# A change to a kernel

A Trainium2 kernel in raw Bass. Each change is traced through the code before it is run; then its result is given, and at the end why.

## The inputs

From the reference program:

~~~python
D_MODEL = 1024
BATCH = 1
SEQ = 256
DEPTH = 2
D_FF = 2816
CHUNK = 128
A_GROUPS = 8
A_GROUP_DIM = 128
A_WIDTH = A_GROUPS * A_GROUP_DIM
B_HEAD_DIM = 64
B_WIDTH = D_MODEL
B_HEADS = B_WIDTH // B_HEAD_DIM
DECAY_LORA = 64
AAA_LORA = 64
MV_LORA = 32
GATE_WIDTH = 2 * D_MODEL
SHIFT_WIDTH_FIRST = 3 * B_WIDTH + DECAY_LORA + AAA_LORA
SHIFT_WIDTH_REST = SHIFT_WIDTH_FIRST + MV_LORA
IN_WIDTH_FIRST = GATE_WIDTH + 2 * A_WIDTH + SHIFT_WIDTH_FIRST
IN_WIDTH_REST = GATE_WIDTH + 2 * A_WIDTH + SHIFT_WIDTH_REST
NORM_EPS = 1e-6
LN_EPS = 1e-5
GN_EPS = 64e-5
_first_inputs = first_inputs
_narrow_inputs = first_inputs
GRID_W = 64
CTX_LEN = 256
N_MIXERS = 3
HEAD_DIM = 64
ROPE_BASE = 10000.0
ROPE_PAIRS_PER_AXIS = HEAD_DIM // 4
Q_BLOCK = 128
NEG_INF = -1e30
DIFF_HEADS = D_MODEL // (2 * HEAD_DIM)
NA_HEADS = D_MODEL // HEAD_DIM
NA_KH_MAX = 8
NA_KW = 16
SWA_HEADS = D_MODEL // HEAD_DIM
SWA_KV_HEADS = SWA_HEADS // 4
SWA_WINDOW = 128
CONV_W = 3
def setup_inputs(seed=0):
    out = dict(first_inputs(seed))
    for name, value in second_inputs(seed + 1).items():
        if name != "x":
            out[name + "_2"] = value
    return out
def setup_inputs(seed=0):
    import zlib
    import numpy as np
    out = dict(_drawn_inputs(seed))
    spreads = {}
    factors = {'ada_b_2': 2.918,
     'norm_mix_2': 5.543,
     'ffn_conv_b_2': 7.887,
     'a_subln_2': 5.155,
     'b_rpb_2': 4.207}
    for name, (base, spread) in spreads.items():
        noise = np.random.default_rng([zlib.crc32(name.encode()), seed]).standard_normal(out[name].shape)
        drawn = base * np.exp(spread * noise) if base else spread * noise
        out[name] = __import__('jax').numpy.asarray(drawn.astype(out[name].dtype))
    for name, factor in factors.items():
        out[name] = (out[name] * factor).astype(out[name].dtype)
    return out
~~~

## The kernel

This version passes the check below. Parts that the changes do not touch are left out, as marked.

~~~python
from contextlib import ExitStack, contextmanager
import numpy as np
import concourse.bass as bass
from concourse import mybir
F32 = mybir.dt.float32
F32R = mybir.dt.float32r
ACT = mybir.ActivationFunctionType
ALU = mybir.AluOpType
AX = mybir.AxisListType
P = 128
D = 1024
T = 256
# ... lines 13 to 16 left out
LORA = 64
MV = 32
CHUNK = 64
HEADS = 16
HD = 64
# ... lines 22 to 30 left out
C_GRAM = 640
C_LEVEL = C_GRAM + 256
C_PAIR_T = C_LEVEL + 5 * CHUNK
C_ID64 = C_PAIR_T + CHUNK
C_CHUNK = C_ID64 + CHUNK
C_SEL = C_CHUNK + 2
NCONST = C_SEL + 8
def constants():
    a = np.arange(P)
    row, col = a[:, None], a[None, :]
    same = row // CHUNK == col // CHUNK
    i, j = a[:, None] % CHUNK, np.arange(CHUNK)[None, :]
# ... lines 43 to 49 left out
    for n in range(6):
        m = (i >> (n + 1) == j >> (n + 1)) & (i >> n & 1 == 1) & (j >> n & 1 == 0)
        if n:
            out[:, C_LEVEL + CHUNK * (n - 1):C_LEVEL + CHUNK * n] = m | (i == j)
    out[:, C_PAIR_T:C_PAIR_T + CHUNK] = ((j >> 1 == i >> 1) & (j & 1 == 1) & (i & 1 == 0)) | (i == j)
    out[:, C_ID64:C_ID64 + CHUNK] = i == j
    for c in range(2):
        out[:, C_CHUNK + c] = (a // CHUNK == c) * np.float32(-DECAY)
# ... lines 58 to 81 left out
    plan, at = {}, 0
# ... lines 83 to 118 left out
def turned_after(l):
    order = projections(l)
    out = [[] for _ in order]
    for j, (s, part, half) in enumerate(order):
# ... lines 123 to 128 left out
        self.base, self.local, self.i, self.per = {}, {}, None, {}
    def next(self, view, k=1):
        if self.i is None:
            self.base[view] = self.base.get(view, 0) + k
            return self.base[view]
        self.local[view] = self.local.get(view, 0) + k
        return self.i * self.per[view] + (self.base.get(view, 0) + self.local[view])
# ... lines 136 to 144 left out
def build(nc, wstream, wada, vecs, cols, consts, x_in, ctx_in, mus, lora, lort, wst, convw, cc, lam,
          toe, rope, out, mod_scr, vfirst_scr):
    ctx = ExitStack()
    with ctx:
        top = nc.sbuf_base
        base = (top + 63) // 64 * 64
        place = {"at": base}
        def sb(name, shape, dt=F32, at=None):
            size = 4 * int(np.prod(shape[1:]))
            if at is None:
                at = place["at"]
                place["at"] += (size + 31) // 32 * 32
# ... lines 157 to 159 left out
        VSIG, VF = (sb(n, [P, NT, D], at=base + 4 * UNIT * k) for k, n in enumerate(("VSIG", "VF")))
        ring = place["at"]
# ... lines 162 to 166 left out
        K_ = sb("K_", [P, NCONST])
# ... lines 168 to 178 left out
        arena = ring + (place["at"] - ring + 511) // 512 * 512
# ... lines 180 to 188 left out
        R, K, V = ar("R", 0, [P, NT, D]), ar("K", 8, [P, NT, D]), ar("V", 16, [P, NT, D])
# ... lines 190 to 200 left out
        GTT = ar("GTT", 77, [CHUNK, P])
        CC_IN, CC = ar("CC_IN", 93, [P, 2 * KT]), ar("CC", 93.5, [P, 2 * KT])
        ABTS = ar("ABT0", 64, [P, 4, 4, P]), ar("ABT1", 80, [P, 4, 4, P])
        LG = ar("LG", 72, [P, 8, 256])
        XX, TM = ar("XX", 40, [P, 8, 2, CHUNK]), ar("TM", 44, [P, 8, CHUNK])
        PM, U = ar("PM", 46, [P, 2, 4, CHUNK]), ar("U", 48, [P, 2, 4, CHUNK])
        S, SG, ST_NEW = (ar(n, at, [P, 4, CHUNK]) for n, at in (("S", 50), ("SG", 52), ("ST_NEW", 53)))
        VA, UA = ar("VA", 8, [P, NT, D]), ar("UA", 16, [P, NT, D])
        MERG, GATE_A, GATE_B = (ar(n, at, [P, NT, D]) for n, at in (("MERG", 24), ("GATE_A", 32), ("GATE_B", 40)))
        WST = ar("WST", 48, [P, 8, P])
        SQ = ar("SQ", 56, [P, NT, D])
        XC = ar("XC", 0, [P, NT, D])
        QTX, QTC = ar("QTX", 8, [P, KT, T]), ar("QTC", 16, [P, KT, T])
        KTT = ar("KTT", 24, [P, KT, 2 * T])
        VV = ar("VV", 40, [P, 4, D])
        PR, PRB = ar("PR", 76, [P, 2, 2, 512]), ar("PRB", 72, [P, 2, 2, 512])
        AT = ar("AT", 84, [P, 2, 512])
        SC = ar("SC", 0, [P, 2, 2, 512])
        BIAS = ar("BIAS", 16, [P, 7, T])
        ROPE = ar("ROPE", 76, [P, 2, NT, 64])
        LAMB = ar("LAMB", 92, [P, 4, HD])
        QK = ar("QK", 64, [P, 512])
        SQH = ar("SQH", 72, [P, 2, 512])
        RB = ar("RB", 62, [P, 2, T])
        JUNK = ar("JUNK", 52, [P, D])
        DIAG = ar("DIAG", 60, [P, NT, P])
        RB_X, DIAG_X = ar("RB_X", 8, [P, T]), ar("DIAG_X", 9, [P, NT, P])
        US = ar("US", 52, [P, 2, NT, 512])
        CV = ar("CV", 76, [P, 2, 4, T])
        HV = ar("HV", 84, [P, 2, 2, T])
        CW = ar("CW", 88, [P, 4, 2 * FT])
        ACC = [ctx.enter_context(nc.psum_tensor(f"ACC{i}", [P, NT, 512], F32)) for i in range(2)]
        TPP = ctx.enter_context(nc.psum_tensor("TP", [P, 2, 512], F32))
        TP = [TPP[:, i, :] for i in range(2)]
        MM = ctx.enter_context(nc.psum_tensor("MM", [P, 2, 512], F32))
        M = [MM[:, i, :] for i in range(2)]
# ... lines 237 to 243 stand in the diff
                 "tf_ready", "hi_feat", "feat_ready", "xn_ready", "ss_ready", "rs_ready", "sil_ready",
                 "hid_ready", "bc_free", "phase_done", "p_ready", "mix_done", "shift0", "shift1", "zero_ready",
                 "mu_land", "mu_rest", "lora_tanh", "lora_tr", "sig_ready", "vsig_ready", "asig_ready",
                 "gn_done", "r_done", "bonus_ready", "merge_done", "res_ready", "x_half", "sq_ready", "sq_free", "diag_ready", "norm_ready",
                 "rb_ready", "rs_pre", "cw_land", "rope_land", "exp_ready",
                 "exp_used", "param_land", "v_stored", "vf_land", "gam_ready", "turned_ready", "abt_ready",
                 "gram_ready", "lg_ready", "xt_ready", "t_ready", "tm_ready", "u_ready", "x_ready", "pp_ready",
                 "pm_even", "pm_odd", "uu_ready", "u_copied", "s_ready", "y_ready", "s_done", "y_done",
                 "s_zero", "wst_land", "va_ready", "gelu_ready", "gate_ready", "const_land", "x_land",
                 "ctx_land", "cc_land", "cc_ready", "mod_stored", "lam_ready", "lam_exp",
                 "lam_land", "q_ready", "sc_ready", "max_ready", "prob_ready", "mix_ready", "at_ready",
                 "o_ready", "o_copied", "o_free", "sc_free", "bias0", "bias1", "bias2", "bias_ready",
                 "bias_free", "u_copy", "quarter_ready", "cv_ready", "cv_conv", "sg_ready", "hv_ready", "out_ready",
                 "out_land", "half_ready"]
        sem = {n: ctx.enter_context(nc.semaphore(n)) for n in names}
        block = ctx.enter_context(nc.Block())
        def row(v):
            return vecs[v:v + 1, :].broadcast_to([P, D])
        def whole(t):
            return t[:, :, :].rearrange("p t n -> p (t n)")
        def heads(t):
            return t[:, :, :].rearrange("p t (h d) -> p (t h) d", d=HD)
        def shifted(l, n):
            if n == 1:
                return LOR[:, :, 0:SHIFT[l] - 3 * D], SHIFT[l] - 3 * D, 3 * D
            n = max(n, 1)
            half = (n - 1) % 2
            return (R, K, V)[(n - 1) // 2][:, :, 512 * half:512 * half + 512], 512, 512 * (n - 1)
# ... lines 272 to 277 stand in the diff
            return slice(at + CHUNK * (n // 2), at + CHUNK * (n // 2) + CHUNK)
        def four(t):
            return t.rearrange("p (n x) -> p n x", x=CHUNK)
        def head(g, n):
            return slice(512 * g + HD * n, 512 * g + HD * n + HD)
        EACH = [[(s, q, hp) for q in range(NT) for hp in range(8)] for s in range(2)]
        ORDER = [0, 0, 1, 0, 1] * 5 + [0] + [1] * 6
        PAIR_TURNS = [EACH[s][ORDER[:n].count(s)] for n, s in enumerate(ORDER)]
        OWN_LAST = 25
        QUADS = [n for n, turn in enumerate(PAIR_TURNS) if turn[2] % 4 == 3]
        ROOT_AT, SCALE_AT, TURN_AT = OWN_LAST + 2, OWN_LAST + 3, OWN_LAST + 4
        def head_out(s, t, k, n=1):
            if s:
                return QTC[:, k:k + n, P * t:P * t + P]
            return XN[:, t, P * k:P * k + n * P].rearrange("p (h n) -> p h n", n=P)
        def turn_column(n):
            s, q, hp = PAIR_TURNS[n]
            return 16 * s + 8 * q + hp
        def bias_rows(n, r):
            q, hp = n // 8, n % 8
            dy = 3 - (2 * q + r)
            return (BIAS[64 * r:64 * r + 64, 2 * (n % 3):2 * (n % 3) + 2, :],
                    toe[hp, :, :, dy:dy + 4, :].rearrange("q h k c -> q h (k c)"))
        def ident(n=P):
            return K_[0:n, C_ID:C_ID + n]
        def diag_of(s, first):
            return DIAG_X if first and s == 0 else DIAG
# ... lines 305 to 307 left out
        def _(eng):
# ... lines 309 to 366 left out
            for n, (t, a, b) in enumerate(((0, 0, D), (1, 0, 512), (1, 512, D))):
# ... lines 368 to 371 left out
        def _(pe):
# ... lines 373 to 377 left out
            def mm(*a, **k):
                return pe.matmul(*a, skip_group_check=True, **k)
            def unit_wide(h_hi, h_lo, part, width=512, tiles=NT, mid=None, fresh=False):
                ready = c.next("lo_ready")
                pe.wait_ge(sem["hi_ready"], ready)
                s, acc = st["u"] % SPLIT, ACC[st["b"] % 2]
                def with_hi(k):
                    w = w_hi[:, s, width * k:width * k + width]
                    for t in range(tiles):
                        mm(acc[:, t, 0:width], h_hi[:, 4 * part + k, P * t:P * t + P], w,
                           start=part == 0 and k == 0, stop=False)
                        mm(acc[:, t, 0:width], h_lo[:, 4 * part + k, P * t:P * t + P], w, start=False, stop=False)
                def with_lo(k):
                    w = w_lo[:, s, width * k:width * k + width]
                    for t in range(tiles):
                        last = mm(acc[:, t, 0:width], h_hi[:, 4 * part + k, P * t:P * t + P], w,
# ... lines 394 to 417 left out
            def unit_across(part, fresh=False):
                ready = c.next("lo_ready")
                pe.wait_ge(sem["hi_ready"], ready)
                s, acc = st["u"] % SPLIT, ACC[st["b"] % 2]
                def with_hi(k):
                    for m in range(4):
                        at = 512 * k + P * m
                        out_ = acc[:, m // 2, T * (m % 2):T * (m % 2) + T]
                        mm(out_, w_hi[:, s, at:at + P], HA_hi[:, 4 * part + k, :],
                           start=part == 0 and k == 0 and m % 2 == 0, stop=False)
                        mm(out_, w_hi[:, s, at:at + P], HA_lo[:, 4 * part + k, :], start=False, stop=False)
                def with_lo(k):
                    for m in range(4):
                        at = 512 * k + P * m
                        last = mm(acc[:, m // 2, T * (m % 2):T * (m % 2) + T], w_lo[:, s, at:at + P],
# ... lines 433 to 455 left out
            def block_tokens(h_hi, h_lo, between):
                pe.wait_ge(sem[f"acc_free{st['b'] % 2}"], c.next(f"acc_free{st['b'] % 2}"))
                acc = ACC[st["b"] % 2]
                for t in range(NT):
                    for part in range(2):
# ... lines 461 to 463 left out
                        for k in range(4):
                            a, al = (z[:, 4 * part + k, P * t:P * t + P] for z in (h_hi, h_lo))
                            cols_ = slice(512 * k, 512 * k + 512)
                            mm(acc[:, t, :], a, w_hi[:, s, cols_], start=part == 0 and k == 0, stop=False)
                            mm(acc[:, t, :], a, w_lo[:, s, cols_], start=False, stop=False)
                            last = mm(acc[:, t, :], al, w_hi[:, s, cols_], start=False, stop=part == 1 and k == 3)
# ... lines 470 to 476 left out
            def down_part(j, k, n, tiles=range(NT)):
                s = (st["u"] + j) % SPLIT
                acc = ACC[(st["b"] + n) % 2]
                cols_ = slice(1024 * k + 512 * n, 1024 * k + 512 * n + 512)
                for t in tiles:
                    a, al = (z[:, 2 * j + k, P * t:P * t + P] for z in (FT_hi, FT_lo))
                    first, end = j == 0 and k == 0, j == FT // 2 - 1 and k == 1
                    mm(acc[:, t, :], a, w_hi[:, s, cols_], start=first, stop=False)
                    mm(acc[:, t, :], a, w_lo[:, s, cols_], start=False, stop=False)
                    last = mm(acc[:, t, :], al, w_hi[:, s, cols_], start=False, stop=end)
# ... lines 487 to 520 left out
            def turn(src, n, dst=None, k0=0):
                pe.wait_ge(sem[f"tp_free{st['tp'] % 2}"], c.next(f"tp_free{st['tp'] % 2}"))
                bank = TP[st["tp"] % 2]
# ... lines 524 to 546 left out
            def row_rates(s, first=False):
                pe.wait_ge(sem["diag_ready"], c.next("diag_ready"))
                for t in range(NT):
                    last = mm(M[s][:, P * t:P * t + P], K_[:, C_ONE:C_ONE + P], diag_of(s, first)[:, t, :],
# ... lines 551 to 578 left out
            def mixer(l):
# ... lines 580 to 585 left out
                bank = TP[st["tp"] % 2]
# ... lines 587 to 597 left out
                def up(w, part):
                    for t in range(NT):
                        pe.wait_ge(sem[f"acc_free{st['b'] % 2}"], c.next(f"acc_free{st['b'] % 2}"))
                        for n in range(2):
                            last = mm(ACC[st["b"] % 2][:, n, :], LORT[:, part, P * t:P * t + P],
# ... lines 603 to 605 left out
                def sums(t, tri):
# ... lines 607 to 609 left out
                    for n in range(2):
                        last = mm(ACC[st["b"] % 2][:, n, :], K_[:, tri:tri + P], T1[:, t, 512 * n:512 * n + 512],
# ... lines 612 to 625 left out
                for t in range(NT):
                    for q in range(KT):
                        last = mm(M[0][:, 4 * q + 2 * t:4 * q + 2 * t + 2], T1[:, t, P * q:P * q + P],
                                  K_[:, C_CHUNK:C_CHUNK + 2], start=True, stop=True)
# ... lines 630 to 638 left out
                if l:
                    pe.transpose(M[0][0:CHUNK, 0:P], GT[:, :, :, :, :].rearrange("p l w s k -> p (l w s k)"),
                                 ident()).then_inc(sem["gt_ready"], 1)
                gate_products(24)
# ... lines 643 to 651 left out
                for t in range(NT):
                    pe.wait_ge(sem[f"acc_free{st['b'] % 2}"], c.next(f"acc_free{st['b'] % 2}"))
                    for g in range(8):
                        last = mm(ACC[st["b"] % 2][:, g // 4, P * (g % 4):P * (g % 4) + P], WST[:, g, :],
# ... lines 656 to 665 left out
            def mod_units(l, a, b):
                for n in range(a, b):
                    group, k = divmod(n, 8)
                    bank = MOD_BANK[group]
                    pe.wait_ge(sem[f"ada_land{n % ADA_SLOTS}"], c.next(f"ada_land{n % ADA_SLOTS}", 16 * ada_parts(n)))
                    for j in range(4):
                        last = mm(bank[32 * j:32 * j + 32, :], CB[:, k, :],
                                  ADW[:, ada_slot(l, n), 512 * j:512 * j + 512], start=k == 0, stop=k == 7)
                    last.then_inc(sem["ada_used"], 1)
            def gate_products(n):
                a, b = st["gate"], min(st["gate"] + n, 24)
                if a == 0:
                    st["b"] += st["b"] % 2
                    pe.wait_ge(sem["acc_free0"], c.next("acc_free0"))
                    pe.wait_ge(sem["lo_ready"], c.next("lo_ready"))
                s = st["u"] % SPLIT
                for i in range(a, b):
                    k, t, m = i // 6, i // 3 % 2, i % 3
                    last = mm(ACC[0][:, t, :], (HA_hi, HA_hi, HA_lo)[m][:, k, P * t:P * t + P],
                              (w_hi, w_lo, w_hi)[m][:, s, 512 * k:512 * k + 512], start=k == 0 and m == 0, stop=False)
                if b == 24:
                    last.then_inc(sem["unit_done"], 1)
                    st["u"] += 1
                st["gate"] = b % 24
            def mod_sums(l, group):
                pe.wait_ge(sem["ada_copied"], 3 * l + group + 1)
                bank = SUM_BANK[group]
                for f in range(4):
                    at = 32 * group + 8 * f
                    last = mm(bank[:, at:at + 8], ADAS[:, group % 2, P * f:P * f + P],
                              K_[:, C_SEL:C_SEL + 8], start=True, stop=True)
                last.then_inc(sem["ada_sum"], 1)
            def turned_keys(i, p):
                g, t = divmod(i, 2)
                for n, src in enumerate((KK, R, AA, K)):
                    last = pe.transpose(TP[1 - p % 2][:, P * n:P * n + P],
                                        src[:, t, P * (4 * g + p):P * (4 * g + p) + P], ident())
                last.then_inc(sem["turned_ready"], 1)
            def wkv_parallel(l, g, t):
# ... lines 705 to 709 left out
                    pe.wait_ge(sem["ada_copied"], 3 * l + 1)
                    turned_keys(i, 0)
                    turned_keys(i, 1)
                else:
                    pe.wait_ge(sem["s_done"], c.next("s_done"))
                for p in (2, 3):
                    pe.wait_ge(sem["abt_ready"], c.next("abt_ready"))
                    turned_keys(i, p)
                for pair in range(2):
                    if pair:
                        pe.wait_ge(sem["abt_ready"], c.next("abt_ready", 2))
                        pe.wait_ge(sem["lg_ready"], c.next("lg_ready"))
                    for p in (2 * pair, 2 * pair + 1):
                        for b in range(2):
                            at = 256 * (p % 2) + P * b
                            for tok in CHUNKS:
                                for hb, of in enumerate(CHUNKS):
                                    last = mm(M[hb][tok, at:at + P].rearrange("p (a n) -> p a n", a=2),
                                              ABT[of, p, 2 + b, tok], ABT[of, p, 0:2, tok], start=True, stop=True)
                    last.then_inc(sem["gram_ready"], 1)
                    if pair == 0:
                        if i == 0:
                            pe.wait_ge(sem["exp_ready"], c.next("exp_ready", 6))
                        unit = 8 + 4 * i
                        mod_units(l, unit, unit + in_grams)
                        if i == 0:
                            mod_sums(l, 0)
                if (g, t) == (1, 0):
# ... lines 738 to 800 stand in the diff
                ABT = ABTS[i % 2]
                for ch, rows in enumerate(CHUNKS):
                    if t == 0 and ch == 0:
                        pe.wait_ge(sem["s_zero"], c.next("s_zero"))
                    if ch:
                        if i < 2:
                            mod_units(l, 11 + 4 * i, 12 + 4 * i)
                        if i == 3:
                            gate_products(3)
                        pe.wait_ge(sem["s_done"], c.next("s_done"))
                    for n in range(8):
                        of = CHUNKS[n % 2]
                        last = mm(M[n % 2][side(ch, n), place(n)], ABT[of, n // 2, 0, rows], S[of, n // 2, :],
                                  start=False, stop=True)
                    last.then_inc(sem["pp_ready"], 1)
                    for n in range(8):
                        of = CHUNKS[n % 2]
                        mm(Y_[n % 2][side(ch, n), place(n)], ABT[of, n // 2, 1, rows], S[of, n // 2, :],
                           start=False, stop=False)
                    if ch and i < 3:
                        pe.wait_ge(sem["abt_ready"], c.next("abt_ready", 0) + 1)
                    for n in range(8):
                        p, of = n // 2, CHUNKS[n % 2]
                        mm(TP[ch][of, CHUNK * p:CHUNK * p + CHUNK], K[rows, t, head(g, n)], V[rows, t, head(g, n)],
                           start=p == 0, stop=False)
                    pe.wait_ge(sem["pm_even"], c.next("pm_even"))
                    pe.wait_ge(sem["pm_odd"], c.next("pm_odd"))
                    for n in range(8):
                        half = side(ch, n)
                        last = mm(M[n % 2][rows, place(n, 256)], XX[half, n, 1, :], PM[half, n % 2, n // 2, :],
                                  start=False, stop=True)
                    last.then_inc(sem["uu_ready"], 1)
                    if i < 3:
                        if (i, ch) == (0, 0):
                            pe.wait_ge(sem["keys_ready"], c.next("keys_ready"))
                        turned_keys(i + 1, ch)
                    if i == 3:
                        gate_products(3)
                    pe.wait_ge(sem["u_copied"], c.next("u_copied"))
                    for n in range(8):
                        p, of = n // 2, CHUNKS[n % 2]
                        last = mm(TP[ch][of, CHUNK * p:CHUNK * p + CHUNK], AA[rows, t, head(g, n)], U[rows, n % 2, p, :],
                                  start=False, stop=True)
                    last.then_inc(sem["s_ready"], 1)
                    for n in range(8):
                        last = mm(Y_[n % 2][side(ch, n), place(n)], LG[rows, n, CHUNK:P], U[rows, n % 2, n // 2, :],
# ... lines 847 to 850 left out
            def project(l):
                turned = turned_after(l)
                for j, (s, _, _) in enumerate(projections(l)):
                    block_wide(*((HB_hi, HB_lo) if s else (HA_hi, HA_lo)), fresh=j in (0, 6),
                               between=first_scores if j + 1 == len(turned) else None)
                    if l and j == 0:
                        normed_features(XC, 1)
                    for _, _, (g, _) in turned[j]:
# ... lines 859 to 869 left out
            def scores(n, s, q, hp):
                keys = slice(T, 2 * T) if s else slice(0, 2 * T)
                for hb in range(2):
                    rows = slice(HD * hb, HD * hb + HD)
                    pe.wait_ge(sem["sc_free"], c.next("sc_free"))
                    mm(ACC[(n + st["z"]) % 2][:, hb, 0:keys.stop - keys.start], (QTC if s else QTX)[rows, hp, P * q:P * q + P],
                       KTT[rows, hp, keys], start=True, stop=True).then_inc(sem["sc_ready"], 1)
            def turn_probs(n, s, heads_):
                nk = 2 if s else 4
                for hb in range(heads_):
                    pe.wait_ge(sem["mix_ready"], c.next("mix_ready"))
                    pe.wait_ge(sem[f"tp_free{st['tp'] % 2}"], c.next(f"tp_free{st['tp'] % 2}"))
                    for k in range(nk):
                        last = pe.transpose(TP[st["tp"] % 2][:, P * k:P * k + P],
# ... lines 884 to 886 left out
            def values(n, s, hp, heads_):
                nk, w = 2 if s else 4, P // heads_
                pe.wait_ge(sem["o_free"], c.next("o_free"))
                for hb in range(heads_):
                    pe.wait_ge(sem["at_ready"], c.next("at_ready"))
                    for k in range(nk):
                        kt = k if s == 0 else 2 + k
                        last = mm(M[n % 2][:, w * hb:w * hb + w], AT[:, st["at"] % 2, P * k:P * k + P],
# ... lines 895 to 897 left out
            def values_across(n, hp):
                pe.wait_ge(sem["o_free"], c.next("o_free"))
                pe.wait_ge(sem["at_ready"], c.next("at_ready", 2))
                for k in range(4):
                    for hb in range(2):
                        rows = slice(HD * hb, HD * hb + HD)
                        last = mm(M[n % 2][rows, 0:P], VV[:, k, P * hp + HD * hb:P * hp + HD * hb + HD],
# ... lines 905 to 907 left out
            def head_feature(s, g):
                pe.wait_ge(sem["xn_ready"], c.next("xn_ready"))
                pe.wait_ge(sem[f"tp_free{st['tp'] % 2}"], c.next(f"tp_free{st['tp'] % 2}"))
                for k in range(2):
                    for t in range(NT):
                        last = pe.transpose(TP[st["tp"] % 2][:, (NT * k + t) * P:(NT * k + t + 1) * P],
# ... lines 914 to 987 left out
        class Side:
# ... lines 989 to 1002 left out
            def pair(self):
                self.b += 1
                return ACC[(self.b - 1) % 2]
            def bank(self):
                self.tp += 1
                return TP[(self.tp - 1) % 2]
# ... lines 1009 to 1023 left out
        def _(act):
# ... lines 1025 to 1029 left out
            def split(n):
                for _ in range(min(n, NUNITS - e.u)):
# ... lines 1032 to 1036 left out
                    act.activation(w_hi[:, s, 0:w], unit[:, 0:w], ACT.Copy).then_inc(sem["hi_ready"], 1)
# ... lines 1038 to 1067 left out
            def raw_features(late=2):
                e.skip_turns(4)
                for g in range(KT // 2):
                    act.wait_ge(sem["tf_ready"], c.next("tf_ready"))
                    act.activation(HA_hi[:, 2 * g:2 * g + 2, :].rearrange("p k n -> p (k n)"), TF[:, g % 2, :],
                                   ACT.Copy).then_inc(sem["hi_feat"], 1)
# ... lines 1074 to 1098 left out
            def feature_hi(dst, gain=None):
                act.wait_ge(sem["tp_ready"], c.next("tp_ready"))
                bank = e.bank()[:, :].rearrange("p (k n) -> p k n", n=T)
                if gain is None:
                    act.activation(dst, bank, ACT.Copy).then_inc(sem["hi_feat"], 1)
# ... lines 1104 to 1133 left out
                    modulated(0, 0, 1, (2, 3))
                    split(5)
                else:
                    split(9)
                e.skip(11, 2)
            def evacuate(dst, name, func=ACT.Identity, width=512, ahead=2):
                act.wait_ge(sem["unit_done"], e.reached())
                acc = e.pair()
                for t in range(NT):
                    last = act.activation(dst[:, t, :], acc[:, t, 0:width], func, scale=RN[:, t:t + 1])
                last.then_inc(sem[name], 1)
                act.drain().then_inc(e.acc_free(), 1)
                split(ahead)
            def cols(t, j):
                return t[:, :, 512 * j:512 * j + 512]
            def mod_copy(l, group):
                act.wait_ge(sem["ada_used"], ADA_UNITS * l + 8 * group + 8)
                act.activation(ADAS[:, group % 2, :], MOD_BANK[group][:, :], ACT.Copy).then_inc(sem["ada_copied"], 1)
            def turned(n, p):
                act.wait_ge(sem["turned_ready"], c.next("turned_ready"))
                act.activation(ABTS[n % 2][:, p, :, :].rearrange("p a n -> p (a n)"), TP[1 - p % 2][:, :], ACT.Copy) \
                    .then_inc(sem["abt_ready"], 1)
            def wkv(l, n, between=None):
                if between:
                    turned(n, 0)
                    turned(n, 1)
                    between()
                turned(n, 2)
# ... lines 1162 to 1183 stand in the diff
                for ch, rows in enumerate(CHUNKS):
                    act.wait_ge(sem["pp_ready"], c.next("pp_ready"))
                    act.activation(PM[rows, 0, :, :], four(M[0][rows, 0:256]), ACT.Copy).then_inc(sem["pm_even"], 1)
                    act.wait_ge(sem["uu_ready"], c.next("uu_ready"))
                    act.activation(U[rows, :, :, :].rearrange("p a n x -> p a (n x)"), MM[rows, :, 256:512], ACT.Copy) \
                        .then_inc(sem["u_copied"], 1)
                    if n < 3:
                        turned(n + 1, ch)
            def mixer(l):
                raw_features()
                w = SHIFT[l] - 3 * D
                split(1)
                evacuate(cols(R, 0), "p_ready", ahead=1)
                evacuate(LOR[:, :, 0:w], "p_ready", width=w)
                if l == 0:
                    act.wait_ge(sem["lam_ready"], c.next("lam_ready"))
                    act.activation(ST[:, 20:22], ST[:, 18:20], ACT.Exp).then_inc(sem["lam_exp"], 1)
                    act.wait_ge(sem["cc_land"], c.next("cc_land", 16))
                    act.activation(CC[:, :], CC_IN[:, :], ACT.Silu)
                    act.drain()
                    act.activation(CB[:, :, :].rearrange("p k (s n) -> p k s n", s=2),
                                   CC[:, :].rearrange("p (k s) -> p k s", s=2).unsqueeze(3).broadcast_to([P, KT, 2, 16]),
                                   ACT.Copy).then_inc(sem["cc_ready"], 1)
                evacuate(cols(R, 1), "p_ready")
                act.wait_ge(sem["mix_done"], c.next("mix_done", 2))
                act.activation(LOR[:, :, 0:LORA], LOR[:, :, 0:LORA], ACT.Tanh).then_inc(sem["lora_tanh"], 1)
                c.next("mix_done", 5)
                evacuate(cols(K, 0), "p_ready")
# ... lines 1212 to 1215 left out
                for part in range(2):
                    rows = slice(LORA * part, LORA * part + LORA)
                    last = act.activation(LORT[rows, part, :], bank[rows, 0:T], ACT.Copy)
                if l:
                    last = act.activation(LORT[0:MV, 2, :], bank[0:MV, T:2 * T], ACT.Copy)
                last.then_inc(sem["lora_tr"], 1)
                act.drain().then_inc(e.tp_free(), 1)
                evacuate(cols(V, 0), "p_ready", ahead=0)
                act.wait_ge(sem["kk_ready"], c.next("kk_ready"))
                act.activation(whole(AA), whole(KK), ACT.Square).then_inc(sem["ss_ready"], 1)
                evacuate(cols(V, 1), "p_ready", ahead=0)
# ... lines 1227 to 1293 left out
            def project(l):
# ... lines 1295 to 1301 left out
                turned = turned_after(l)
                for j, (s, part, half) in enumerate(projections(l)):
                    if j + 1 == len(turned):
# ... lines 1305 to 1307 left out
                    if part == V_PART:
                        act.wait_ge(sem["unit_done"], e.reached())
                        acc = e.pair()
                        act.activation(VV[:, 2 * s:2 * s + 2, 512 * half:512 * half + 512], acc[:, :, :], ACT.Copy)
                        act.drain().then_inc(e.acc_free(), 1)
                    elif s:
                        act.wait_ge(sem["unit_done"], e.reached())
                        acc = e.pair()
                        act.activation(cols(XN, half), acc[:, :, :], ACT.Copy)
# ... lines 1317 to 1320 left out
                    for which in turned[j]:
                        take_turned(*which)
                    if j + 1 < len(turned):
                        split(2 if j + 2 < len(turned) else 1)
                    if l == 0 and j in (1, 2):
                        modulated(0, 0, 0, (0, 1) if j == 1 else (2, 3))
            def take_turned(s, part, groups):
                for g in groups:
# ... lines 1329 to 1332 left out
                    act.activation(dst, bank[:, :].rearrange("p (k n) -> p k n", n=T), ACT.Copy,
# ... lines 1334 to 1338 left out
            def turned_probs(n, nk, at):
                act.wait_ge(sem["tp_ready"], c.next("tp_ready"))
                bank = e.bank()
                act.activation(AT[:, at % 2, 0:nk * P], bank[:, 0:nk * P], ACT.Copy).then_inc(sem["at_ready"], 1)
                act.drain().then_inc(e.tp_free(), 1)
            def exps(n, nk, biased):
                st0 = 8 * (n % 2)
                for hb in range(2):
                    if biased or hb == 0:
                        act.wait_ge(sem["max_ready"], c.next("max_ready"))
                    src = SC[:, n % 2, hb, :] if biased else ACC[(n + e.z) % 2][:, hb, 0:nk * P]
# ... lines 1350 to 1391 left out
            def attend():
                def high_output(n):
                    q, hp = n // 8, n % 8
                    act.wait_ge(sem["o_ready"], c.next("o_ready"))
                    act.activation(HA_hi[:, hp, P * q:P * q + P], M[n % 2][:, 0:P], ACT.Copy).then_inc(sem["hi_feat"], 1)
# ... lines 1397 to 1410 left out
            def conv_ffn(l, s):
# ... lines 1412 to 1418 left out
                def conv(b, dyn=None):
                    act.wait_ge(sem["unit_done"], e.reached())
                    acc = e.pair()
                    if dyn is None:
                        act.activation(US[:, 0, :, :], acc[:, :, :], ACT.Copy)
# ... lines 1424 to 1436 left out
                def hidden(b, dst):
                    act.wait_ge(sem["hv_ready"], c.next("hv_ready"))
                    act.activation(dst, HV[:, b % 2, :, :], ACT.Copy).then_inc(sem["hi_feat"], 1)
# ... lines 1440 to 1477 left out
        def _(dve):
# ... lines 1479 to 1641 left out
            def v_residual(t, g, steps=range(3)):
                v, first, rate = (cols(z, g)[:, t, :] for z in (V, VF, VSIG))
# ... lines 1644 to 1696 left out
            def mask(col, n, width=P):
                return K_[:, col:col + width].unsqueeze(1).broadcast_to([P, n, width])
            def mod_columns(l, group):
                dve.wait_ge(sem["ada_sum"], 3 * l + group + 1)
                sums = SUM_BANK[group][:, 32 * group:32 * group + 32] \
                    .rearrange("p (f j s) -> p f j s", f=4, j=4)
                for m in (2 * group, 2 * group + 1):
# ... lines 1704 to 1711 left out
                if group != 1:
                    w = group // 2
                    gain = (G_NMIX, G_NFFN)[w] + 8 * l
                    stt(MODS[:, l, w, :, :], MODC[:, l, 2 * w + 1, :, :], 1.0, per_head(COL[:, gain:gain + 8], KT, 2),
                        ALU.add, ALU.mult)
            def wkv(l, g, t):
                if (g, t) == (0, 0):
                    scaled_keys(1)
                if l and (g, t) == (0, 1):
                    v_residual(slice(1, 2), 0)
                    dve.drain().then_inc(sem["v_ready"], 1)
                if t == 0:
                    dve.drain()
                    dve.memset(S[:, :, :], 0.0)
                    dve.drain().then_inc(sem["s_zero"], 1)
                if (g, t) == (0, 0):
                    scaled_rest(1)
                    dve.drain().then_inc(sem["keys_ready"], 1)
                for h in range(2):
                    dve.wait_ge(sem["gram_ready"], c.next("gram_ready"))
                    for hb in range(2):
                        last = tt(LG[:, 4 * h + hb:4 * h + 4:2, :], M[hb][:, :].rearrange("p (a n) -> p a n", a=2),
                                  mask(C_GRAM, 2, 256), ALU.mult)
                    last.then_inc(sem["lg_ready"], 1)
                    dve.drain()
                    low = LG[:, 4 * h:4 * h + 4, 0:CHUNK]
                    tt(low, low, mask(C_ID64, 4, CHUNK), ALU.add)
                    dve.drain()
                    tt(XX[:, 4 * h:4 * h + 4, 1, :], low, mask(C_PAIR_T, 4, CHUNK), ALU.mult).then_inc(sem["xt_ready"], 1)
# ... lines 1741 to 1750 stand in the diff
                        shift_mix(l, 6, (j,))
                        if l == 0 and j == 2:
                            dve.drain().then_inc(sem["v_ready"], 1)
                    if l and (g, t) == (0, 1) and j < 3:
                        v_residual(slice(0, 2), 1, (j,))
                        if j == 2:
                            dve.drain().then_inc(sem["v_ready"], 1)
                    if g == 0 and j >= 3:
                        bonus(l, g, t, j - 3)
                    if g and j in (0, 1, 4):
                        bonus(l, g, t, min(j, 2))
                if g == 0:
                    bonus(l, g, t, 2)
                for ch, rows in enumerate(CHUNKS):
                    at = 16 * g + 2 * t + ch
                    gam = GAM[:, at:at + 13:4].unsqueeze(2).broadcast_to([P, 4, CHUNK])
                    other = CHUNKS[1 - ch]
                    dve.wait_ge(sem["pp_ready"], c.next("pp_ready"))
                    dve.tensor_copy(PM[other, 1, :, :], four(M[1][other, 0:256])).then_inc(sem["pm_odd"], 1)
                    tt(SG[:, :, :], S[:, :, :], gam, ALU.mult)
                    dve.wait_ge(sem["s_ready"], c.next("s_ready"))
                    tt(ST_NEW[:, :, :], four(TP[ch][:, 0:256]), gam, ALU.mult)
                    dve.drain()
                    tt(S[:, :, :], ST_NEW[:, :, :], SG[:, :, :], ALU.add).then_inc(sem["s_done"], 1)
                    dve.wait_ge(sem["y_ready"], c.next("y_ready"))
                    y = four(R[:, t, 512 * g:512 * g + 512])
                    dve.tensor_copy(y[rows, 0:8:2, :], four(Y_[0][rows, 0:256]))
                    dve.tensor_copy(y[rows, 1:8:2, :], four(Y_[1][other, 0:256])).then_inc(sem["y_done"], 1)
# ... lines 1779 to 1809 left out
            def mixer(l):
# ... lines 1811 to 1835 left out
                if l:
                    dve.wait_ge(sem["gt_ready"], c.next("gt_ready"))
                    dve.tensor_copy(GTT[:, :], M[0][0:CHUNK, 0:P]).then_inc(sem["gt_copied"], 1)
                dve.wait_ge(sem["wst_land"], c.next("wst_land", 16))
                tt(WST[:, :, :], WST[:, :, :], mask(C_TRIU, 8), ALU.mult)
# ... lines 1841 to 1964 left out
            def pair_peak(n):
                st0, w = 8 * (n % 2), T if PAIR_TURNS[n][0] else 2 * T
                dve.wait_ge(sem["sc_ready"], c.next("sc_ready", 2))
                dve.tensor_reduce(ST[:, st0 + 2:st0 + 4], ACC[(n + e.z) % 2][:, :, 0:w], AX.X, ALU.max, negate=True) \
# ... lines 1969 to 1979 left out
            def biased_peak(n):
                st0 = 8 * (n % 2)
                for hb in range(2):
# ... lines 1983 to 1986 left out
                    dve.tensor_tensor_reduce(SC[:, n % 2, hb, :].rearrange(h2, n=T),
                                             ACC[(n + e.z) % 2][:, hb, :].rearrange(h2, n=T),
# ... lines 1989 to 2001 left out
            def project(l):
# ... lines 2003 to 2008 left out
                turned = turned_after(l)
                for j, (s, part, half) in enumerate(projections(l)):
                    if j + 1 == len(turned):
# ... lines 2012 to 2028 left out
                    e.skip_turns(2 * len(turned[j]))
                    if j + 1 < len(turned):
                        split(2 if j + 2 < len(turned) else 1)
# ... lines 2032 to 2153 left out
            def conv_ffn(l, s, src):
# ... lines 2155 to 2160 left out
                def conv(b, dyn=None):
                    e.skip(2, 1)
                    acc = US[:, 0, :, :] if dyn is None else ACC[(e.b - 1) % 2]
# ... lines 2164 to 2250 left out
        def _(pool):
# ... lines 2252 to 2282 left out
            def mixer(l):
# ... lines 2284 to 2296 left out
                if not l:
                    pool.dma_start(vfirst_scr, V[:, :, :]).then_inc(sem["v_stored"], 16)
# ... lines 2299 to 2304 left out
                pool.tensor_tensor(heads(SQ), heads(V), BN[:, :, :].rearrange("p t h -> p (t h)").unsqueeze(2)
# ... lines 2306 to 2326 left out
            pool.dma_start(K_[:, :], consts).then_inc(sem["const_land"], 16)
# ... lines 2328 to 2381 left out
def kernel(**inputs):
# ... lines 2383 to 2387 left out
    for l in range(2):
        for n, name in enumerate(("rwkv_w0", "rwkv_a0", "rwkv_k_k", "rwkv_k_a", "rwkv_r_k", "rwkv_gn_g", "rwkv_gn_b",
                                  "sgu_ln_g", "sgu_ln_b")):
            vecs[10 * l + n] = i[name][l].reshape(-1)
        for at, name in ((G_FFN1, "ffn1_norm"), (G_MIX, "mix_norm"), (G_FFN2, "ffn2_norm"), (G_NMIX, "norm_mix_2"),
                         (G_NFFN, "norm_ffn_2")):
# ... lines 2394 to 2432 left out
~~~

## The check

Each version is built for the chip and then run in the instruction-level simulator with its race detector on. The run must end, and the outputs must be finite and agree with the reference within bounds. A version can fail by a data race, a semaphore race, a deadlock, NaN or inf, wrong values, a read of memory that it has not written, or a refusal by the build. The simulator fills memory that was never written with NaN and refuses most reads of bytes that still belong to an earlier tile.

## Change 1, to the kernel above

~~~diff
--- before.py
+++ after.py
@@ -237,7 +237,7 @@
         A4 = [ACC[0][:, 0, :], ACC[0][:, 1, :], ACC[1][:, 0, :], ACC[1][:, 1, :]]
         MOD_BANK, SUM_BANK = (TP[0], A4[0], A4[1]), (A4[1], A4[0], A4[1])
         Y_ = A4[2:4]
-        INV = (ACC[1], TPP)
+        INV = (ACC[1], TPP, MM)
         names = ["land0", "land1", "ada_land0", "ada_land1", "ada_land2", "ada_land3",
                  "ada_land4", "ada_land5", "ada_land6", "ada_land7", "ada_used", "ada_copied", "ada_sum", "gt_ready", "gt_copied", "bc0", "bc1", "kk_ready", "keys_ready", "kk_summed", "v_ready", "rk_land", "hi_ready", "lo_ready",
                  "unit_done", "acc_ready", "acc_free0", "acc_free1", "tp_ready", "tp_free0", "tp_free1",
@@ -272,6 +272,9 @@
         def arrival(u):
             return raw[:, u % RAW, :], f"land{u % RAW}"
         CHUNKS = (slice(0, CHUNK), slice(CHUNK, 2 * CHUNK))
+        THIRDS = (range(0, 3), range(3, 6), range(6, 8))
+        def inverse(n, turned, rows):
+            return INV[n // 3][rows, turned, CHUNK * (n % 3):CHUNK * (n % 3) + CHUNK]
         def side(ch, n):
             return CHUNKS[ch ^ n % 2]
         def place(n, at=0):
@@ -738,63 +741,71 @@
                     mod_sums(l, 1)
                 if (g, t) == (1, 1):
                     mod_sums(l, 2)
-                for h in range(2):
-                    if h:
+                for third, group in enumerate(THIRDS):
+                    if third == 1:
                         mod_units(l, unit + in_grams, unit + in_grams + behind_turn)
-                    pe.wait_ge(sem["xt_ready"], c.next("xt_ready"))
-                    if i and h == 0:
+                    if third < 2:
+                        pe.wait_ge(sem["xt_ready"], c.next("xt_ready"))
+                    if i and third == 0:
                         pe.wait_ge(sem["y_done"], c.next("y_done", 2))
-                    for n in range(4):
+                    if third == 2:
+                        pe.wait_ge(sem["lg_ready"], c.next("lg_ready"))
+                    for n in group:
                         for ch, tok in enumerate(CHUNKS):
-                            xt, one = XX[tok, 4 * h + n, 1, :], K_[tok, C_ID64:C_ID64 + CHUNK]
-                            mm(INV[h][tok, 0, CHUNK * n:CHUNK * n + CHUNK], xt, one, start=True, stop=True)
-                            last = mm(INV[h][CHUNKS[1 - ch], 1, CHUNK * n:CHUNK * n + CHUNK], one, xt,
+                            xt, one = XX[tok, n, 1, :], K_[tok, C_ID64:C_ID64 + CHUNK]
+                            mm(inverse(n, 0, tok), xt, one, start=True, stop=True)
+                            last = mm(inverse(n, 1, CHUNKS[1 - ch]), one, xt, start=True, stop=True)
+                    last.then_inc(sem["u_ready"], 1)
+                def level_t(third):
+                    pe.wait_ge(sem["x_ready"], c.next("x_ready"))
+                    for n in THIRDS[third]:
+                        for ch, tok in enumerate(CHUNKS):
+                            last = mm(inverse(n, 0, CHUNKS[1 - ch]), LG[tok, n, 0:CHUNK], XX[tok, n, 0, :],
                                       start=True, stop=True)
+                    last.then_inc(sem["t_ready"], 1)
+                def level_x(third):
+                    pe.wait_ge(sem["tm_ready"], c.next("tm_ready"))
+                    for n in THIRDS[third]:
+                        for ch, tok in enumerate(CHUNKS):
+                            across = CHUNKS[1 - ch]
+                            xt, tm = XX[across, n, 1, :], TM[across, n, :]
+                            mm(inverse(n, 0, tok), xt, tm, start=True, stop=True)
+                            last = mm(inverse(n, 1, across), tm, xt, start=True, stop=True)
                     last.then_inc(sem["u_ready"], 1)
-                pe.wait_ge(sem["lg_ready"], c.next("lg_ready"))
+                for j in range(1, 6):
+                    fill = i == 3 and j > 1
+                    if fill:
+                        gate_products(1)
+                    level_t(0)
+                    if j > 1:
+                        level_x(2)
+                    level_t(1)
+                    if j < 5:
+                        level_x(0)
+                    if fill:
+                        gate_products(1)
+                    level_t(2)
+                    if j < 5:
+                        level_x(1)
                 if (g, t) == (1, 0) or l and (g, t) == (0, 1):
                     pe.wait_ge(sem["v_ready"], c.next("v_ready"))
+                pe.wait_ge(sem["tm_ready"], c.next("tm_ready"))
+                for n in range(8):
+                    for ch, tok in enumerate(CHUNKS):
+                        mm(Y_[n % 2][side(ch, n), place(n)], LG[tok, n, P + CHUNK:P + 2 * CHUNK],
+                           V[tok, t, head(g, n)], start=n < 2, stop=False)
+                pe.wait_ge(sem["tm_ready"], c.next("tm_ready", 2))
+                for n in range(8):
+                    for ch in range(2):
+                        across = CHUNKS[1 - ch]
+                        last = mm(TP[n % 2][side(ch, n), place(n)], TM[across, n, :], XX[across, n, 1, :],
+                                  start=True, stop=True)
+                    if n >= 6:
+                        last.then_inc(sem["u_ready"], 1)
                 for n in range(8):
                     for ch, tok in enumerate(CHUNKS):
                         mm(M[n % 2][side(ch, n), place(n)], LG[tok, n, P:P + CHUNK], V[tok, t, head(g, n)],
                            start=n < 2, stop=False)
-                for j in range(1, 6):
-                    for h in range(2):
-                        if i == 3 and j > 1 and h == 0:
-                            gate_products(1)
-                        pe.wait_ge(sem["x_ready"], c.next("x_ready"))
-                        for n in range(4):
-                            for ch, tok in enumerate(CHUNKS):
-                                last = mm(INV[h][CHUNKS[1 - ch], 0, CHUNK * n:CHUNK * n + CHUNK],
-                                          LG[tok, 4 * h + n, 0:CHUNK], XX[tok, 4 * h + n, 0, :], start=True, stop=True)
-                        last.then_inc(sem["t_ready"], 1)
-                    if i == 3 and j > 1:
-                        gate_products(1)
-                    if j == 5:
-                        pe.wait_ge(sem["tm_ready"], c.next("tm_ready"))
-                        for n in range(8):
-                            for ch, tok in enumerate(CHUNKS):
-                                mm(Y_[n % 2][side(ch, n), place(n)], LG[tok, n, P + CHUNK:P + 2 * CHUNK],
-                                   V[tok, t, head(g, n)], start=n < 2, stop=False)
-                        pe.wait_ge(sem["tm_ready"], c.next("tm_ready"))
-                        for n in range(8):
-                            for ch in range(2):
-                                across = CHUNKS[1 - ch]
-                                last = mm(TP[n % 2][side(ch, n), place(n)], TM[across, n, :], XX[across, n, 1, :],
-                                          start=True, stop=True)
-                            if n >= 6:
-                                last.then_inc(sem["u_ready"], 1)
-                        break
-                    for h in range(2):
-                        pe.wait_ge(sem["tm_ready"], c.next("tm_ready"))
-                        for n in range(4):
-                            for ch, tok in enumerate(CHUNKS):
-                                across = CHUNKS[1 - ch]
-                                xt, tm = XX[across, 4 * h + n, 1, :], TM[across, 4 * h + n, :]
-                                mm(INV[h][tok, 0, CHUNK * n:CHUNK * n + CHUNK], xt, tm, start=True, stop=True)
-                                last = mm(INV[h][across, 1, CHUNK * n:CHUNK * n + CHUNK], tm, xt,
-                                          start=True, stop=True)
-                        last.then_inc(sem["u_ready"], 1)
                 pe.wait_ge(sem["x_ready"], c.next("x_ready", 2))
             def wkv_chain(l, g, t):
                 i = 2 * g + t
@@ -1162,22 +1173,17 @@
                 turned(n, 3)
                 if n >= 2:
                     mod_copy(l, n - 1)
-                for h in range(2):
-                    act.wait_ge(sem["u_ready"], c.next("u_ready"))
-                    act.activation(XX[:, 4 * h:4 * h + 4, :, :].rearrange("p n a x -> p a n x"),
-                                   INV[h][:, :, 0:256].rearrange("p a (n x) -> p a n x", n=4),
-                                   ACT.Copy).then_inc(sem["x_ready"], 1)
-                for j in range(1, 6):
-                    for h in range(2):
+                for j in range(6):
+                    for third, group in enumerate(THIRDS if j < 5 else ()):
                         act.wait_ge(sem["u_ready"], c.next("u_ready"))
-                        if j < 5:
-                            act.activation(XX[:, 4 * h:4 * h + 4, :, :].rearrange("p n a x -> p a n x"),
-                                           INV[h][:, :, 0:256].rearrange("p a (n x) -> p a n x", n=4),
-                                           ACT.Copy).then_inc(sem["x_ready"], 1)
-                        else:
-                            act.activation(XX[:, h:8:2, 1, :],
-                                           TP[h][:, 0:256].rearrange("p (n x) -> p n x", n=4),
-                                           ACT.Copy).then_inc(sem["x_ready"], 1)
+                        act.activation(XX[:, group.start:group.stop, :, :].rearrange("p n a x -> p a n x"),
+                                       INV[third][:, :, 0:CHUNK * len(group)].rearrange("p a (n x) -> p a n x", x=CHUNK),
+                                       ACT.Copy).then_inc(sem["x_ready"], 1)
+                    for h in range(0 if j < 5 else 2):
+                        act.wait_ge(sem["u_ready"], c.next("u_ready"))
+                        act.activation(XX[:, h:8:2, 1, :],
+                                       TP[h][:, 0:256].rearrange("p (n x) -> p n x", n=4),
+                                       ACT.Copy).then_inc(sem["x_ready"], 1)
                     if n >= 2 and j in (2, 3):
                         act.wait_ge(sem["ada_used"], ADA_UNITS * l + 16 + 4 * (n - 2) + 2 * (j - 1))
                         split(1)
@@ -1741,10 +1747,10 @@
                 for group in {(0, 1): (0,), (1, 1): (1, 2)}.get((g, t), ()):
                     mod_columns(l, group)
                 for j in range(5):
-                    for h in range(2):
+                    for third, group in enumerate(THIRDS):
                         dve.wait_ge(sem["t_ready"], c.next("t_ready"))
-                        tt(TM[:, 4 * h:4 * h + 4, :], INV[h][:, 0, 0:256].rearrange("p (n x) -> p n x", n=4),
-                           mask(C_LEVEL + CHUNK * j, 4, CHUNK), ALU.mult).then_inc(sem["tm_ready"], 1)
+                        tt(TM[:, group.start:group.stop, :], four(INV[third][:, 0, 0:CHUNK * len(group)]),
+                           mask(C_LEVEL + CHUNK * j, len(group), CHUNK), ALU.mult).then_inc(sem["tm_ready"], 1)
                     if g and j in (2, 3):
                         split(1)
                     if (g, t) == (0, 0) and j < 3:
~~~

### Trace

1. The hunks in order.
 - `INV` gains `MM`: six PSUM banks (ACC[1], TPP, MM).
 - `THIRDS` (3, 3, 2 heads) and `inverse(n, turned, rows)` are new.
 - PE `wkv_parallel`: the inverse goes by thirds. Waits on xt_ready, lg_ready, x_ready, tm_ready and v_ready move, as do increments of u_ready and t_ready. The M products with V move behind the TP products, and the gate_products calls move.
 - ACT `wkv`: copies per third, `j in range(6)`.
 - DVE `wkv`: TM per third.

2. Indices. `inverse` gives n=0..2 ACC[1] columns 0..191, n=3..5 TPP columns 0..191, n=6,7 MM columns 0..127. The ACT source `INV[third][:, :, 0:CHUNK * len(group)]` is 192, 192 or 128 columns and the destination XX[:, 0:3], [3:6], [6:8]. TM and `mask(..., len(group), CHUNK)` have the same shapes. `MM` is bound before `INV`. The products stay at 64 fp32 columns, inside one bank. ACT and DVE may both read PSUM; no SBUF is added.

3. Counts per wkv call.
 - u_ready: PE 3 initial, then level_x(0) x4 (j=1..4), level_x(1) x4, level_x(2) x4 (j=2..5), then 2 at n=6 and 7: 17. ACT waits 15+2=17.
 - x_ready: ACT 15+2. PE waits 15 in level_t and 2 at the end.
 - t_ready: PE 15, DVE 15.
 - tm_ready: DVE 15. PE waits 12 in level_x, then 1, then 2: 15.
 - lg_ready: DVE 2, PE one in the pair loop and one at third 2.
 - xt_ready: 2 and 2.
 All balance.

4. Do counts name the right third? The PE order is t0,t1,x0,t2,x1 at j=1, and t0,x2,t1,x0,t2,x1 at j=2..4; j=5 is t0,x2,t1,t2. The tm waits therefore run 0,1,2,0,1,2, as DVE produces them. x_ready value 4 (j=2, t0) is ACT's third 0 after x0. The u_ready order is x0,x1,x2, matching ACT. At j=5, x2 belongs to level 4 and precedes t2. Each agrees.

5. Deadlock? t2 at j=1 needs x_ready 3, from the third initial u_ready, already issued. At j=2, t0 needs ACT's copy of x0; x2 needs DVE's third TM, which needs t2 of j=1, issued. t1 needs x1, issued. No cycle in a middle trip, nor at j=5. After the loop tm 13..15 need t0..t2 of j=5, all issued.

6. Initial reads. Third 0 reads XX heads 0..2, under the first xt_ready. Third 1 reads heads 3..5, under the second, which covers both halves. Third 2 reads heads 6,7, covered too. `LG[..., 0:CHUNK]` with the identity is written before a drain and before xt_ready. DVE writes XX[:, 4:8, 1] before the second xt_ready, while ACT may write heads 0..2: disjoint.

7. Is MM free at third 2? DVE reads the second Gram pair from M into LG, the last read carrying lg_ready; PE waits for exactly that second value before n=6. The earlier chain's reads of MM are behind pp/pm/u_copied waits. Thirds 0 and 1 do not touch MM. ACC[1] keeps its y_done wait of 2 at third 0. TPP is reached after s_done and the abt_ready waits in the pair loop, as its previous use was. These are closed.

8. Reuse inside the levels. level_t(third) overwrites bank 0 of its pair after x_ready, so ACT has read both banks. level_x overwrites both after tm_ready, so DVE has read bank 0. Different thirds never share a bank, so one third's read beside another third's write is no collision. DVE rewrites TM of a third only after a t_ready issued after its level_x; ACT rewrites XX only after the u_ready of the products that read it. The Trainium skill says matmuls start and complete in program order, so the attached increments cover earlier ones.

9. After the loop. Y_ is ACC[1]: the first tm wait (13) is third 0 of level 5, so DVE has left it; ACT left it before t0. TP needs third 1, TM of heads 6,7 needs third 2; `c.next("tm_ready", 2)` gives 15. Only then is M written, so MM third 2 is read too. Even heads' XX copy follows n=6, while n=7 reads an odd head and writes TP[1]: disjoint. Closed.

10. has_written. Inverse products all use start=True and accumulate nothing. Then `start=n < 2` on M clears each bank on both chunks: n=0 reaches both sides of M[0], n=1 both of M[1]. Columns 256..511, used by `place(n, 256)`, come out clear, so uu overwrites once and the pp products accumulate onto the V products. Y_ gets its own n<2 starts. No group is open in M, TPP or ACC[1] while an inverse product clears bits there.

11. v_ready. The wait stays before both V uses. At l=1, (0,1) DVE raises it before its levels; at (1,0) the awaited one comes from (0,1) at j==2; at l=0 from an earlier call. The later wait cannot add a cycle. V writes during the levels, `shift_mix(l, 6, (j,))` and `v_residual(slice(0, 2), 1, (j,))`, are of the other 512 columns while g=0 is read.

12. Gate and mod. fill gives 2 calls at j=2..5: 8, as before. The first may wait lo_ready at the start of j=2; DVE can by then finish its level 1 since t2 is issued, and no split lies between there and the old point. ACT's pending third-2 copy of level 1 has no split behind it before j==2. `mod_units` behind third==1 precedes all levels, so ACT's ada_used waits at j 2,3 keep their source. in_grams and behind_turn are in left out lines, unaltered.

13. Row tiles. The M products with V now come last, and the final x_ready wait is met by ACT's TP copies, which do not depend on them. The chain then writes M[1] on chunk 1 from row chunk 1 (n=1, ch=0), where V product n=7, ch=0 wrote chunk 1 from row chunk 0. No semaphore lies between. The Trainium skill warns that TensorE writes from different row tiles into one bank and quadrant may collide on the chip, though matmuls complete in program order. Before, u_ready and x_ready stood between. For values the order holds, since both are on one queue in program order. Whether the race detector flags two writes of one queue is not shown by any line. This remains the one open exposure.

14. Weighing. Counts, bank ownership and accumulation bits close. The riskiest new access is the inverse in MM: its entry is closed by the second `lg_ready` wait, its exit by `c.next("tm_ready", 2)` before the M products. The remaining risk is the row-tile adjacency of step 13, a possible race report. The forecast is that the version passes, with that reservation.

Verdict before the run: it passes the check (chance of passing: 77 in 100).

### Result

The version failed with a data race.

~~~text
PsumBankConflict: PSUM bank conflict (core 0): PE WRITE(MM) and the earlier PE WRITE(MM) both use PSUM bank 7, partitions 64-95, and nothing orders them: the earlier instruction is PE instruction #1621 and engine PE is only synchronized with PE instructions through #1606. PSUM collision: two Tensor Engine matmuls from different row tiles (stationary operands at SBUF partitions 0 and 64, tiling mode 64x64) write the same PSUM bank quadrant (partitions 64-127 and 64-127) without ordering. The PE array runs different row tiles of one tiling mode concurrently; on trn2 this is NRT error 1004 (PSUM_COLLISION) at 4 or more fp32 columns per matmul and silently wrong sums at 1-2 columns.
Prior Instruction I-1951 :  PE Matmult out=[dt.float32@MM_set+66240:[[1024, 64], [1, 64]]] in=[dt.float32@V_79_set+448:[[2048, 64], [1, 64]], dt.float32@LG_97_set+1920:[[2048, 64], [1, 64]]] start_tensor_calc=False stop_tensor_calc=False tile_size=(64, 64) tile_position=(0, 64) 
Current Instruction I-1956 :  PE Matmult out=[dt.float32@MM_set+66048:[[1024, 64], [1, 64]]] in=[dt.float32@S_102_set+16384:[[256, 64], [1, 64]], dt.float32@ABT0_95_set+131072:[[2048, 64], [1, 64]]] start_tensor_calc=False stop_tensor_calc=True tile_size=(64, 64) tile_position=(64, 64) 
~~~

## Trying a fix

Step 13 found this fault. I-1951, MM offset 66240, is its V product n=7 (M[1], column 192); I-1956, offset 66048, is its chain product n=1 (column 0). The repair is to put a completion wait between them: V products move ahead of the TP products that feed `x_ready`.

~~~diff
--- before.py
+++ after.py
@@ -797,4 +797,8 @@
                 pe.wait_ge(sem["tm_ready"], c.next("tm_ready", 2))
                 for n in range(8):
+                    for ch, tok in enumerate(CHUNKS):
+                        mm(M[n % 2][side(ch, n), place(n)], LG[tok, n, P:P + CHUNK], V[tok, t, head(g, n)],
+                           start=n < 2, stop=False)
+                for n in range(8):
                     for ch in range(2):
                         across = CHUNKS[1 - ch]
@@ -803,8 +807,4 @@
                     if n >= 6:
                         last.then_inc(sem["u_ready"], 1)
-                for n in range(8):
-                    for ch, tok in enumerate(CHUNKS):
-                        mm(M[n % 2][side(ch, n), place(n)], LG[tok, n, P:P + CHUNK], V[tok, t, head(g, n)],
-                           start=n < 2, stop=False)
                 pe.wait_ge(sem["x_ready"], c.next("x_ready", 2))
             def wkv_chain(l, g, t):
~~~

The last TP product now follows every V product, so its `u_ready`, ACT's copy and the final `x_ready` wait order them all before the chain. MM is still entered only after `tm_ready` reaches 15, and no count changes. The remaining risk is a fault in later calls that the stop at I-1956 hid, such as the gate products at i == 3. A pass is likely. Chance of passing: 87 in 100.

The patched version passed the check.

The run confirms that the patch cures the fault in the simulator; the patched version was not run on a chip. It gives up the overlap of the V products with ACT's copies of TP. The V products could instead stand after the n=6 increment, ahead of the n=7 products; that was not run. The forecast's "MM is still entered only after `tm_ready` reaches 15" is too wide: it holds for the V products and what follows them in the call, while the third-2 inverse enters MM after `lg_ready`.

## Why change 1 failed

The deciding rule is in the Trainium skill's PSUM page: TensorE writes from different row tiles of one tiling mode into one bank and quadrant must be synchronized by the software, and queue order does not do that. At 64 fp32 columns an overlap raises an error on a chip; this kernel was not run on one. Before the change these products preceded the levels, whose `u_ready` and `x_ready` rounds covered them.

The trace in hindsight. Step 13 found the pair, the missing semaphore and the earlier protection, then set them aside with "For values the order holds" and "Whether the race detector flags two writes of one queue is not shown by any line". The PSUM page it drew on reports this collision as measured on the chip, so completion in program order could not excuse the pair.

Step 14 called this "remaining risk", ranked the inverse in MM above it and forecast a pass. Step 9 checked the moved products for their entry into `M`, not for what follows them. Step 8's argument from completion order serves writes that an attached increment follows before the wait; the moved products had none. The patched version supplies one by placing them ahead of the TP products.

To carry over. When matmuls move, above all past the last one whose increment a later wait counts, find the TensorE writes before and after them to each bank quadrant they touch, and compare the operands' start partitions. If two such writes come from different row tiles of one tiling mode, a semaphore wait or an explicit drain must cover the earlier one, since queue order is not enough.
